# A change to a kernel

A Trainium2 kernel in raw Bass. Each change is traced through the code before it is run; then its result is given, and at the end why.

## The inputs

From the reference program:

~~~python
D_MODEL = 1024
BATCH = 1
SEQ = 2048
DEPTH = 1
GRID_W = 64
CTX_LEN = 256
DN_HEADS = 4
DN_HEAD_DIM = 128
DN_WIDTH = DN_HEADS * DN_HEAD_DIM
DN_CHUNK = 64
DN_CONV_W = 3
HY_WIDTH = 256
HY_BANDS = 16
HY_EMB = 1 + 2 * HY_BANDS
HY_ORDER = 64
HY_CONV_W = 3
HY_TARGET = 1e-2
HY_FAST = 0.3
HY_SLOW = 1.5
SC_WIDTH = 256
SC_CONV_W = 3
N_BRANCH = 3
A_COLS = 4 * DN_WIDTH + 4 * DN_HEADS
B_OFF = A_COLS
C_OFF = B_OFF + 3 * HY_WIDTH
G_OFF = C_OFF + 3 * SC_WIDTH
N_IN = G_OFF + N_BRANCH * D_MODEL
N_EXPERTS = 16
CAPACITY_FACTOR = 2
EXPERT_FF = 768
NORM_EPS = 1e-6
kernel_name = "hybrid_deltanet_hyena_shortconv_ecmoe_diffusion"
~~~

The reference program's inputs, by name, type and shape:

~~~text
x: float32 [1, 2048, 1024]
c: float32 [1, 1024]
ctx: float32 [1, 256, 1024]
c_ctx: float32 [1024]
ada_w: float32 [1, 1024, 6144]
ada_b: float32 [1, 6144]
norm1_g: float32 [1, 1024]
norm2_g: float32 [1, 1024]
w_in: float32 [1, 1024, 6672]
dn_conv_w: float32 [1, 3, 1536]
dn_a_log: float32 [1, 2, 4]
dn_dt_bias: float32 [1, 2, 4]
dn_norm_g: float32 [1, 128]
hy_conv_w: float32 [1, 3, 768]
hy_conv_b: float32 [1, 768]
hy_w1: float32 [1, 33, 64]
hy_b1: float32 [1, 64]
hy_w2: float32 [1, 64, 64]
hy_b2: float32 [1, 64]
hy_w3: float32 [1, 64, 512]
hy_freq: float32 [1, 64]
hy_d_bias: float32 [1, 256]
sc_conv_w: float32 [1, 3, 256]
w_branch_a: float32 [1, 512, 1024]
w_branch_b: float32 [1, 256, 1024]
w_branch_c: float32 [1, 256, 1024]
w_out: float32 [1, 1024, 1024]
router_w: float32 [1, 1024, 16]
exp_w_gate: float32 [1, 16, 1024, 768]
exp_w_up: float32 [1, 16, 1024, 768]
exp_w_down: float32 [1, 16, 768, 1024]
final_norm_g: float32 [1024]
~~~

## The kernel

This version passes the check below. Parts that the changes do not touch are left out, as marked.

~~~python
import math
from contextlib import ExitStack
import numpy as np
import concourse.bass as bass
from concourse import mybir
F32 = mybir.dt.float32
U32 = mybir.dt.uint32
ALU = mybir.AluOpType
ACT = mybir.ActivationFunctionType
AXX = mybir.AxisListType.X
ds = bass.ds
P = 128
D = 1024
KD = D // P
SEQ, CTX = 2048, 256
TOK = CTX + SEQ
TW = 512
NT = SEQ // TW
GRID_W = 64
HEADS, HD = 4, 128
# ... lines 21 to 32 left out
NE, CAP, FF = 16, 256, 768
# ... lines 34 to 38 left out
R_HYW, R_HYB, R_SCW, R_HYD, R_DNW, R_MLP = 41, 59, 65, 71, 73, 109
# ... lines 40 to 95 left out
def build(nc, A, out, stop=99):
    scr = lambda name, shape: nc.dram_tensor(name, shape, F32).ap()
# ... lines 98 to 105 left out
    mod_d = scr("mod_d", (1, 4 * D))
    x1_d, h2_d = scr("x1_d", (SEQ, D)), scr("h2_d", (SEQ, D + NE))
    with ExitStack() as top:
        used = []
        def sem(name):
            used.append(nc.alloc_semaphore(name))
            return used[-1]
        def recycle():
            nc.clear_and_free_semaphores(list(used))
            nc.all_engine_barrier()
            used.clear()
        def sbt(stack, name, shape, dt=F32):
            return stack.enter_context(nc.sbuf_tensor(name, shape, dt))
        PS = [top.enter_context(nc.psum_tensor(f"bank{i}", [P, 512], F32)) for i in range(8)]
# ... lines 120 to 124 left out
        epst = sbt(top, "epst", [P, 1])
# ... lines 126 to 136 left out
        with ExitStack() as st:
# ... lines 138 to 161 left out
            with nc.Block() as block:
# ... lines 163 to 203 left out
                def _(act):
# ... lines 205 to 237 left out
                    def scaled(g):
                        tiles = groups[g][0]
                        act.wait_ge(rstd_ok, g + 1)
                        for j in range(tiles // 2, tiles):
                            last = act.activation(rows_of(g)[:, j, :], rows_of(g)[:, j, :], ACT.Copy, scale=ss[:, g, j:j + 1])
                        last.then_inc(xn_act, 1)
                    def to_hT(g):
# ... lines 245 to 247 left out
                        for k in range(1, KD, 2):
                            act.wait_ge(xT_mm, g * KD + k + 1)
                            act.activation(h_of(k, off, tiles * P), PS[k % 4][:, 0:tiles * P], ACT.Identity,
                                           bias=sh1[:, k, s:s + 1], scale=gain1[:, k, s:s + 1]).then_inc(ev_act, 1)
# ... lines 252 to 277 left out
                def _(dve):
# ... lines 279 to 328 left out
                    bias = cols[:, R_ADAB:R_ADAB + 16].unsqueeze(2).to_broadcast([P, 16, 2])
# ... lines 330 to 335 left out
                    def scaled(g):
                        tiles = groups[g][0]
                        dve.wait_ge(rstd_ok, g + 1)
                        for j in range(tiles // 2):
                            last = dve.tensor_scalar(rows_of(g)[:, j, :], rows_of(g)[:, j, :], ss[:, g, j:j + 1], None, ALU.mult)
                        last.then_inc(xn_dve, 1)
# ... lines 342 to 439 left out
        with ExitStack() as st:
# ... lines 441 to 447 left out
            NMOD, AB = 8, 3
            ada2, acc, n2g, modb = sbt(st, "ada2", [P, 2, KD, 512]), sbt(st, "acc", [P, AB, 512]), sbt(st, "n2g", [P, D]), sbt(st, "modb", [P, 4, D])
# ... lines 450 to 470 left out
            with nc.Block() as block:
                @block.sync
                def _(sp):
# ... lines 474 to 476 left out
                    def store(g):
# ... lines 478 to 484 left out
                        if kind != 2:
                            dst = (qT_d, kT_d, None, sz_d)[kind]
# ... lines 487 to 489 left out
                        if kind in (1, 2):
                            r = turn_no[g]
                            dst = (None, kN_d, vN_d)[kind]
# ... lines 493 to 522 left out
                def _(pe):
# ... lines 524 to 543 left out
                    def turn(g):
                        r, n = turn_no[g], units[g][2]
                        if units[g][1] == 1:
                            pe.wait_ge(yn_ok, norm_no[g] + 1)
                        else:
                            pe.wait_ge(y_ok, g + 1)
                        if r >= 2:
                            pe.wait_ge(nat_ok, r - 1)
                        for j in range(width(n) // P):
                            last = pe.transpose(PS[6 + r % 2][:, j * P:(j + 1) * P], yb[:, g % YB, j * P:(j + 1) * P], eye[:, :])
                        last.then_inc(tr_mm, 1)
# ... lines 555 to 631 left out
                def _(dve):
# ... lines 633 to 655 left out
                    def normed(g):
                        q, w = norm_no[g], width(units[g][2])
                        scale = HD ** -0.5 if units[g][1] == 0 else 1.0
# ... lines 659 to 672 left out
                    def mod_out(b):
# ... lines 674 to 676 left out
                        dst = modb[:, b // 2, b % 2 * 512:(b % 2 + 1) * 512]
# ... lines 678 to 781 left out
        with ExitStack() as st:
# ... lines 783 to 788 left out
            S, R, V, O = big("S", 2), big("R", 2), big("V", 2), big("O", 4)
# ... lines 790 to 1109 left out
        with ExitStack() as st:
# ... lines 1111 to 1119 left out
            with nc.Block() as block:
# ... lines 1121 to 1128 left out
                def _(pe):
                    def turn(h, n):
                        pe.wait_ge(z_ok, h * NT + n + 1)
                        pe.wait_ge(znat_ok, h * NT + n + 1)
                        for j in range(4):
                            last = pe.transpose(PS[4 + n % 2][:, j * P:(j + 1) * P], tmp[:, n % 2, j * P:(j + 1) * P], eye[:, :])
                        last.then_inc(z_tr, 1)
# ... lines 1136 to 1150 left out
                def _(act):
# ... lines 1152 to 1154 left out
                    with act.Fori(0, 2) as h:
                        for u, (kind, n) in enumerate(kinds):
                            sl = slice(n * TW, (n + 1) * TW)
                            if kind == 5:
# ... lines 1159 to 1161 left out
                                act.activation(tm2[:, :], tmp[:, n % 2, :], ACT.Copy,
                                               scale=cols[:, ds(h + (R_SCW + 2), 1)]).then_inc(c1, 1)
# ... lines 1164 to 1167 left out
                            if kind < 3:
# ... lines 1169 to 1172 left out
                                dst = (x0T[:, ds(h, 1), sl].rearrange("p a t -> p (a t)"), x1s[:, sl], tmp[:, n % 2, :])[kind]
                                act.activation(dst, src, ACT.Identity, bias=cols[:, ds(h + (R_HYB + kind * 2), 1)],
                                               scale=cols[:, ds(h + (R_HYW + 6 + kind * 2), 1)]).then_inc(c1, 1)
# ... lines 1176 to 1199 left out
                def _(dve):
# ... lines 1201 to 1203 left out
                    with dve.Fori(0, 2) as h:
                        for u, (kind, n) in enumerate(kinds):
# ... lines 1206 to 1222 left out
                            else:
                                dst = (x0T[:, ds(h, 1), sl].rearrange("p a t -> p (a t)"), x1s[:, sl], tmp[:, n % 2, :])[kind]
# ... lines 1225 to 1308 left out
        with ExitStack() as st:
# ... lines 1310 to 1316 left out
            with nc.Block() as block:
# ... lines 1318 to 1360 left out
                def _(act):
# ... lines 1362 to 1377 left out
                    dst = fb_d.rearrange("r n k c -> (r n) (k c)")
# ... lines 1379 to 1458 left out
        TILES = SEQ // P
# ... lines 1460 to 1548 left out
        with ExitStack() as st:
            raw, S1, S2, S4 = sbt(st, "raw_w", [P, 2, KD, 2 * P]), *[sbt(st, n, [P, 4, P]) for n in ("S1", "S2", "S4")]
            T1, T2, T4 = [sbt(st, n, [P, 4, TW]) for n in ("T1", "T2", "T4")]
            bw = sbt(st, "bw", [P, KD, 2 * P])
            p1s, p5s, u2s = [sbt(st, n, [P, TW]) for n in ("p1s", "p5s", "u2s")]
            sg, mg = sbt(st, "sg_m", [P, 4, TW]), sbt(st, "mg", [P, 4, TW])
            raw_in, bw_in, mg_st = [sem("raw_in0"), sem("raw_in1")], [sem(f"bw_in{j}") for j in range(3)], [sem(f"mg_st{i}") for i in range(4)]
            p1_mm, p5_mm, c11_mm, u2_mm, c12_mm, u3_mm, c21_mm, o_mm = [sem(n) for n in ("p1_mm", "p5_mm", "c11_mm", "u2_mm", "c12_mm", "u3_mm", "c21_mm", "o_mm")]
            s1_ok, s2_ok, s3_ok, s4_ok = [sem(n) for n in ("s1_ok", "s2_ok", "s3_ok", "s4_ok")]
            t1_ok, t2_ok, t3_ok, t4_ok = [sem(n) for n in ("t1_ok", "t2_ok", "t3_ok", "t4_ok")]
            p1s_ok, p5s_ok, u2s_ok, c11_ok, c12_ok, c22_ok = [sem(n) for n in ("p1s_ok", "p5s_ok", "u2s_ok", "c11_ok", "c12_ok", "c22_ok")]
# ... lines 1560 to 1562 left out
            QP = NQ // 2
# ... lines 1564 to 1569 left out
            X, Y, Z = [lambda q, b=b: PS[b + 3 * (q % 2)] for b in range(3)]
            O = lambda q, i: PS[6 + i % 2]
            sums = lambda q: sum(1 for v in quads[:q] if v[2] > 0)
            with nc.Block() as block:
# ... lines 1574 to 1602 left out
                def _(pe):
                    def product(bank, lhs, rhs, first):
                        for k in range(4):
                            mm = pe.matmul(bank[:, :], lhs[:, k, :], rhs[:, k, :], start=first and k == 0, stop=k == 3, skip_group_check=not first)
                        return mm
                    def branch_product(q, i):
# ... lines 1609 to 1615 left out
                        for k in range(nk):
                            mm = pe.matmul(O(q, i)[:, :], bw[:, k0 + k, r * P:(r + 1) * P], src[:, k, (2 * p + c) * TW:(2 * p + c + 1) * TW],
                                           start=(k == 0), stop=(k == nk - 1))
                        mm.then_inc(o_mm, 1)
                    for q in range(NQ):
# ... lines 1621 to 1635 left out
                        pe.wait_ge(s2_ok, q + 1)
                        pe.wait_ge(t2_ok, p + 1)
                        pe.wait_ge(p1s_ok, q + 1)
                        product(X(q), S2, T2, False).then_inc(u2_mm, 1)
                        if q >= 1:
                            branch_product(q - 1, 1)
                        pe.wait_ge(s4_ok, q + 1)
                        pe.wait_ge(p5s_ok, q + 1)
                        product(Z(q), S4, t(p, 1, 1), False).then_inc(c12_mm, 1)
                        if q >= 1:
                            branch_product(q - 1, 2)
                        pe.wait_ge(s3_ok, q + 1)
                        pe.wait_ge(t3_ok, p + 1)
                        pe.wait_ge(u2s_ok, q + 1)
                        product(X(q), w(q, 1, 0), t(p, 0, 1), False).then_inc(u3_mm, 1)
                        if q >= 1:
                            branch_product(q - 1, 3)
                        pe.wait_ge(t4_ok, p + 1)
                        pe.wait_ge(c22_ok, q + 1)
                        product(X(q), w(q, 1, 1), T4, False).then_inc(c21_mm, 1)
# ... lines 1656 to 1658 left out
                def _(act):
                    def kept(dst, bank, mm, ok, q):
                        act.wait_ge(mm, q + 1)
                        act.activation(dst[:, :], bank[:, :], ACT.Copy).then_inc(ok, 1)
                    def gate(q, i, src, ok):
                        act.wait_ge(ok, q + 1)
                        act.activation(sg[:, i, :], src, ACT.Sigmoid).then_inc(sg_ok[i], 1)
                    for q in range(NQ):
                        if q >= 1:
                            act.wait_ge(c11_ok, q)
                        kept(p1s, X(q), p1_mm, p1s_ok, q)
                        if q >= 1:
                            act.wait_ge(c22_ok, q)
                        kept(p5s, Z(q), p5_mm, p5s_ok, q)
                        gate(q, 0, sg[:, 0, :], c11_ok)
                        if q >= 1:
                            act.wait_ge(c12_ok, q)
# ... lines 1676 to 1683 left out
                def _(dve):
                    def gated(q, i):
                        dve.wait_ge(o_mm, 4 * q + i + 1)
                        dve.wait_ge(sg_ok[i], q + 1)
                        if quads[q][2] == 0:
                            if q >= 3:
                                dve.wait_ge(mg_st[i], 16 * (q // 3))
                            dst = mg[:, i, :]
                        else:
                            dst = sg[:, i, :]
                        dve.tensor_tensor(dst, sg[:, i, :], O(q, i)[:, :], ALU.mult).then_inc(pr_ok[i], 1)
                    def summed(q, i, bank, mm, other, other_ok, ok):
                        dve.wait_ge(mm, q + 1)
                        dve.wait_ge(other_ok, q + 1)
                        if q >= 1:
                            dve.wait_ge(pr_ok[i], q)
                        if sums(q):
                            dve.wait_ge(add_ok[i], sums(q))
                        dve.tensor_tensor(sg[:, i, :], bank[:, :], other[:, :], ALU.add).then_inc(ok, 1)
                    def s1(q):
                        dve.wait_ge(raw_in[q % 2], 16 * (q // 2 + 1))
                        if q >= 1:
                            dve.wait_ge(p5_mm, q)
                        dve.tensor_tensor(S1[:, :, :], w(q, 1, 0), w(q, 1, 1), ALU.add).then_inc(s1_ok, 1)
                    def s2(q):
                        dve.wait_ge(s1_ok, q + 1)
                        if q >= 1:
                            dve.wait_ge(u2_mm, q)
                        dve.tensor_tensor(S2[:, :, :], S1[:, :, :], w(q, 0, 0), ALU.subtract).then_inc(s2_ok, 1)
                    def s3(q):
                        dve.wait_ge(s1_ok, q + 1)
                        dve.tensor_tensor(w(q, 1, 0), w(q, 0, 0), w(q, 1, 0), ALU.subtract).then_inc(s3_ok, 1)
                    def s4(q):
                        dve.wait_ge(s2_ok, q + 1)
                        if q >= 1:
                            dve.wait_ge(c12_mm, q)
                        dve.tensor_tensor(S4[:, :, :], w(q, 0, 1), S2[:, :, :], ALU.subtract).then_inc(s4_ok, 1)
                    def t1(p):
                        dve.wait_ge(p5_mm, QP * p)
                        dve.tensor_tensor(T1[:, :, :], t(p, 0, 1), t(p, 0, 0), ALU.subtract).then_inc(t1_ok, 1)
                    def t2(p):
                        dve.wait_ge(t1_ok, p + 1)
                        dve.wait_ge(u2_mm, QP * p)
                        dve.tensor_tensor(T2[:, :, :], t(p, 1, 1), T1[:, :, :], ALU.subtract).then_inc(t2_ok, 1)
                    def t3(p):
                        dve.wait_ge(t1_ok, p + 1)
                        dve.tensor_tensor(t(p, 0, 1), t(p, 1, 1), t(p, 0, 1), ALU.subtract).then_inc(t3_ok, 1)
                    def t4(p):
                        dve.wait_ge(t2_ok, p + 1)
                        dve.wait_ge(c21_mm, QP * p)
                        dve.tensor_tensor(T4[:, :, :], t(p, 1, 0), T2[:, :, :], ALU.subtract).then_inc(t4_ok, 1)
                    s1(0)
# ... lines 1736 to 1740 left out
                    for q in range(NQ + 1):
                        turn = q == QP - 1
                        if q >= 1:
                            gated(q - 1, 0)
                        if q % QP == 0 and q < NQ:
                            t4(q // QP)
                        if q < NQ:
                            summed(q, 0, Y(q), c11_mm, p1s, p1s_ok, c11_ok)
                        if q + 1 < NQ:
                            s1(q + 1)
# ... lines 1751 to 1753 left out
                        if turn:
                            t1(1)
                        if q >= 1:
                            gated(q - 1, 1)
                        if q < NQ:
                            summed(q, 1, Z(q), c12_mm, u2s, u2s_ok, c12_ok)
                        if q + 1 < NQ:
                            s2(q + 1)
                        if turn:
                            t2(1)
                        if q >= 1:
                            gated(q - 1, 2)
                        if q + 1 < NQ:
                            s4(q + 1)
                        if q < NQ:
                            summed(q, 2, X(q), u3_mm, p5s, p5s_ok, c22_ok)
                        if turn:
                            t3(1)
                        if q >= 1:
                            gated(q - 1, 3)
                @block.gpsimd
                def _(pool):
                    for q in range(NQ):
                        if quads[q][2] == 0:
                            continue
                        for i in range(4):
                            pool.wait_ge(pr_ok[i], q + 1)
                            pool.tensor_tensor(mg[:, i, :], mg[:, i, :], sg[:, i, :], ALU.add).then_inc(add_ok[i], 1)
        if stop == 12:
            return
        yst.close()
        PH.close()
        fst = top.enter_context(ExitStack())
        aff = sbt(fst, "aff", [P, TILES, NE])
        rt = sbt(fst, "rt", [P, N_RT])
        rt_in, mb_in = sem("rt_in"), sem("mb_in")
# ... lines 1790 to 1806 stand in the diff
                    def load_mt(m):
                        sp.dma_start(mt[:, m % 2], mg_d[:, :, m * 2 * P:(m + 1) * 2 * P].rearrange("k p t -> p k t")).then_inc(mt_in[m % 2], 16)
# ... lines 1809 to 1845 stand in the diff
                            pe.wait_ge(h2_cp, t)
                        for k in range(KD):
                            last = pe.transpose(PS[4 + k // 4][:, k % 4 * P:(k % 4 + 1) * P], h2[:, t % HB, k * P:(k + 1) * P], eye[:, :])
                        last.then_inc(h2_tr, 1)
                    def route(t):
                        pe.wait_ge(h2_cp, t + 1)
                        if t == 0:
                            pe.wait_ge(rw_in, 32)
                        if t >= 1:
                            pe.wait_ge(ex_ok, t)
# ... lines 1856 to 1889 stand in the diff
                            dve.wait_ge(h2_st[t % HB], 16 * (t // HB))
# ... lines 1891 to 1921 stand in the diff
                            act.wait_ge(lg_mm, t - 1)
# ... lines 1923 to 1954 stand in the diff
            affS, votes = sbt(st, "affS", [P, 2, P]), sbt(st, "votes", [P, 1])
            cand, up, full = sbt(st, "cand", [P, 3, 1], U32), sbt(st, "up", [P, 1], U32), sbt(st, "full", [P, 1], U32)
            thrB, cnt = sbt(st, "thrB", [P, P]), sbt(st, "cnt", [P, 4])
            need, zsum = sbt(st, "need", [P, NE]), sbt(st, "zsum", [P, 16])
            slotu, digu, digf = sbt(st, "slotu", [P, TILES, NE], U32), sbt(st, "digu", [P, 2, TILES, NE], U32), sbt(st, "digf", [P, 2, TILES, NE])
            affS_tr, affS_ok, c0_ok, voted, vote_mm, full_ok, pair_ok, cand_ok = sem("affS_tr"), sem("affS_ok"), sem("c0_ok"), sem("voted"), sem("vote_mm"), sem("full_ok"), sem("pair_ok"), sem("cand_ok")
            thrB_ok, thr_tr, cnt_ok, cntB_ok, mask_ok, pos_mm, d_ch = sem("thrB_ok"), sem("thr_tr"), sem("cnt_ok"), sem("cntB_ok"), sem("mask_ok"), sem("pos_mm"), sem("d_ch")
            hot_ok, list_mm, z_ch, spread_ok, idx_mm, slots_ok, aff_st = sem("hot_ok"), sem("list_mm"), sem("z_ch"), sem("spread_ok"), sem("idx_mm"), sem("slots_ok"), sem("aff_st")
            wgu = sbt(st, "wgu", [P, 2, 2, KD, FF])
            wd = sbt(st, "wd", [P, FT, D])
            xe, xeT = sbt(st, "xe", [P, 2, 2, D + NE]), sbt(st, "xeT", [P, 2, KD, CAP])
            hid, sgm, gm1 = sbt(st, "hid_e", [P, FT, CAP]), sbt(st, "sgm", [P, 2, CAP]), sbt(st, "gm1", [P, 2, CAP])
            ye = sbt(st, "ye", [P, 2, D])
# ... lines 1968 to 1973 left out
            mask = hid[:, 0:2, :].rearrange("p g (t e) -> p g t e", e=NE)
            least, slot, chosen = [hid[:, r, :].rearrange("p (t e) -> p t e", e=NE) for r in (2, 3, 4)]
# ... lines 1976 to 1978 left out
            with nc.Block() as block:
                @block.sync
                def _(sp):
                    sp.dma_start(h2_d[:, D:D + NE].rearrange("(t p) e -> p t e", p=P), aff[:, :, :]).then_inc(aff_st, 16)
                    with sp.Fori(0, NE // 2) as i:
# ... lines 1984 to 1991 left out
                def _(dve):
# ... lines 1993 to 2001 left out
                    def threshold():
# ... lines 2003 to 2006 left out
                        for i in range(BITS):
# ... lines 2008 to 2011 left out
                            dve.tensor_scalar(hits[:, 0:2, :], affS[:, :, :], c.bitcast(F32), 0.0, ALU.is_ge, ALU.add, accum_out=votes[:, :]).then_inc(voted, 1)
# ... lines 2013 to 2020 left out
                    def slots():
                        thr = cand[:, BITS % 3, :].bitcast(F32)
                        dve.tensor_copy(thrB[:, :], thr.to_broadcast([P, P])).then_inc(thrB_ok, 1)
                        for g, op in enumerate((ALU.is_gt, ALU.is_equal)):
                            for h in range(2):
                                dve.tensor_scalar(hits[:, 2 * g + h, :], affS[:, h, :], thr, 0.0, op, ALU.add, accum_out=cnt[:, 2 * g + h:2 * g + h + 1]).then_inc(cnt_ok, 1)
                        dve.wait_ge(cnt_ok, 4)
                        dve.tensor_copy(cntB[:, :, :], cnt[:, :].unsqueeze(2).to_broadcast([P, 4, P])).then_inc(cntB_ok, 1)
                        dve.wait_ge(thr_tr, 1)
                        limit = PS[2][:, 0:NE].unsqueeze(1).to_broadcast([P, TILES, NE])
                        for g, op in enumerate((ALU.is_gt, ALU.is_equal)):
                            dve.tensor_tensor(mask[:, g], aff[:, :, :], limit, op).then_inc(mask_ok, 1)
# ... lines 2033 to 2043 left out
                        link(dve.scalar_tensor_tensor(slot[:, :, :], chosen[:, :, :], -2.0 * CAP, slot[:, :, :], ALU.mult, ALU.add))
                        link(dve.tensor_scalar(slotu[:, :, :], slot[:, :, :], 2.0 * CAP, None, ALU.add))
# ... lines 2046 to 2048 left out
                    def one_hot(g):
# ... lines 2050 to 2052 left out
                        index = rt[:, T_IDX:T_IDX + TILES].unsqueeze(2).to_broadcast([P, TILES, 8])
# ... lines 2054 to 2057 left out
                    def listed(g):
# ... lines 2059 to 2065 left out
                        dve.tensor_reduce(zsum[:, :], own[:, :, :].rearrange("p e b -> p b e"), AXX, ALU.add).then_inc(z_ch, 1)
                        dve.wait_ge(z_ch, 2 * g + 2)
                        dve.tensor_tensor(spread[:, :, :], row, zsum[:, :].unsqueeze(1).to_broadcast([P, 8, 16]), ALU.mult).then_inc(spread_ok, 1)
# ... lines 2069 to 2077 left out
                    with dve.Fori(0, NE // 2) as i:
                        for b in range(2):
# ... lines 2080 to 2086 left out
                            for m in range(4):
                                j, c = m // 2, m % 2
                                dve.wait_ge(dn_mm, at * 4 + m + 1)
                                g2 = modb[:, 3, c * 512:(c + 1) * 512]
                                dve.scalar_tensor_tensor(ye[:, j, c * 512:(c + 1) * 512], PS[6 + c][:, :], xe[:, b, j, ds(at + D, 1)], g2,
                                                         ALU.mult, ALU.mult).then_inc(ye_ok, 1)
                @block.scalar
                def _(act):
                    def to_sbuf(at, b):
                        for k2 in range(KD // 2):
                            act.wait_ge(xe_tr, at * 4 + k2 + 1)
                            act.activation(xeT[:, b, 2 * k2:2 * k2 + 2, :].rearrange("p k t -> p (k t)"), PS[k2][:, :], ACT.Copy).then_inc(xe_cp, 1)
                    def expert(i, b, more):
# ... lines 2100 to 2102 left out
                            act.wait_ge(gs_ok, at * FT + f + 1)
                            act.activation(sgm[:, f % 2, :], PS[4 + f % 2][:, 0:CAP], ACT.Sigmoid).then_inc(sg_ok, 1)
                        if more:
                            to_sbuf(at + 1, 1 - b)
                    to_sbuf(0, 0)
                    with act.Fori(0, NE // 2 - 1) as i:
                        for b in range(2):
                            expert(i, b, True)
                    expert(NE // 2 - 1, 0, True)
                    expert(NE // 2 - 1, 1, False)
                @block.tensor
                def _(pe):
                    def threshold():
# ... lines 2116 to 2122 stand in the diff
                    def slots():
                        pe.wait_ge(thrB_ok, 1)
                        pe.transpose(PS[2][:, 0:P], thrB[:, :], eye[:, :]).then_inc(thr_tr, 1)
                        pe.wait_ge(cntB_ok, 1)
                        for g in range(2):
                            for h in range(2):
                                pe.matmul(PS[3 + g][:, 0:17 * NE], cntB[:, 2 * g + h, :], rt[:, (T_E0, T_E1)[h]:(T_E0, T_E1)[h] + 17 * NE], start=(h == 0), stop=False)
                        for g in range(2):
                            pe.wait_ge(mask_ok, g + 1)
                            pe.matmul(PS[3 + g][:, 0:TILES * NE], rt[:, T_SU:T_SU + P], mask[:, g].rearrange("p t e -> p (t e)"), start=False, stop=True).then_inc(pos_mm, 1)
                    def lists(g):
                        pe.wait_ge(hot_ok, 32 * g + 32)
# ... lines 2135 to 2140 left out
                    def turn(i, b, at):
                        pe.wait_ge(xe_in[b], i * 32 + 32)
                        for k2 in range(KD // 2):
                            for k in (2 * k2, 2 * k2 + 1):
                                for j in range(2):
                                    last = pe.transpose(PS[k2][:, (k % 2 * 2 + j) * P:(k % 2 * 2 + j + 1) * P], xe[:, b, j, k * P:(k + 1) * P], eye[:, :])
                            last.then_inc(xe_tr, 1)
                    def expert(i, b, more):
# ... lines 2149 to 2158 left out
                        if more:
                            turn(i + b, 1 - b, at + 1)
# ... lines 2161 to 2177 left out
                    turn(0, 0, 0)
                    lists(1)
                    with pe.Fori(0, NE // 2 - 1) as i:
                        for b in range(2):
                            expert(i, b, True)
                    expert(NE // 2 - 1, 0, True)
                    expert(NE // 2 - 1, 1, False)
                @block.gpsimd
                def _(pool):
# ... lines 2187 to 2196 left out
                    with pool.Fori(0, NE // 2) as i:
                        for b in range(2):
                            at = i * 2 + b
                            gather(ds((at + 1) % NE, 1), 1 - b, at + 2)
                            for j in range(2):
                                pool.wait_ge(ye_ok, at * 4 + j * 2 + 2)
                                plainly(pool)
                                pool.indirect_dma_start(x1_d, bass.IndirectOffsetOnAxis(idc[:, b, j:j + 1], 0), ye[:, j, :], None,
                                                        compute_op=ALU.add).then_inc(ye_st, 16)
                            pool.wait_ge(ye_st, at * 32 + 32)
                            pool.sem_inc(ye_free, 1)
                    pool.wait_ge(xe_in[0], 32 * (NE // 2 + 1))
        if stop == 15:
            return
        with ExitStack() as st:
# ... lines 2212 to 2214 left out
            with nc.Block() as block:
# ... lines 2216 to 2229 left out
                def _(act):
                    act.preload_act_table_set("natural_log_exp_and_others")
                    def square(t):
# ... lines 2233 to 2235 left out
                        act.activation(sqf[:, t % 2, :], x1b[:, t, :], ACT.Square, accum_out=sf[:, t, :]).then_inc(n_sq, 1)
                    square(0)
                    for t in range(TILES):
                        act.wait_ge(n_sq, t + 1)
                        act.activation(sf[:, t, :], sf[:, t, :], ACT.Ln, bias=epst[:, 0:1], scale=1.0 / D).then_inc(n_ln, 1)
# ... lines 2241 to 2243 left out
                        act.activation(sf[:, t, :], sf[:, t, :], ACT.Exp, scale=-0.5).then_inc(n_rt, 1)
# ... lines 2245 to 2259 left out
~~~

## The check

Each version is built for the chip and then run in the instruction-level simulator with its race detector on. The run must end, and the outputs must be finite and agree with the reference within bounds. A version can fail by a data race, a semaphore race, a deadlock, NaN or inf, wrong values, a read of memory that it has not written, or a refusal by the build. The simulator fills memory that was never written with NaN and refuses most reads of bytes that still belong to an earlier tile.

## Change 1, to the kernel above

~~~diff
--- before.py
+++ after.py
@@ -1790,17 +1790,30 @@
         fgb = sbt(fst, "fgb", [P, D])
         modb = sbt(fst, "mods", [P, 4, D])
         with ExitStack() as st:
-            XB, HB = 3, 3
+            XB, HB, NP = 4, 3, TILES // 2
             wo, rw = sbt(st, "wo", [P, KD, D]), sbt(st, "rw", [P, KD, NE])
+            S1, S2, S4 = [sbt(st, n, [P, 4, P]) for n in ("S1_o", "S2_o", "S4_o")]
+            T1, T2, T4 = [sbt(st, n, [P, 4, 512]) for n in ("T1_o", "T2_o", "T4_o")]
+            p1s, p5s, u2s = [sbt(st, n, [P, 512]) for n in ("p1s_o", "p5s_o", "u2s_o")]
             mt = sbt(st, "mt", [P, 2, KD, 2 * P])
             xt, x1 = sbt(st, "xt", [P, 2, D]), sbt(st, "x1", [P, XB, D])
             sqx, h2, h2T = sbt(st, "sqx", [P, D]), sbt(st, "h2", [P, HB, D]), sbt(st, "h2T", [P, 2, KD, P])
             s1 = sbt(st, "s1", [P, XB, 1])
             mx, sm = sbt(st, "mx", [P, 2, 1]), sbt(st, "sm", [P, 2, 1])
             wo_in, rw_in, mt_in, xt_in = [sem("wo_in0"), sem("wo_in1")], sem("rw_in"), [sem("mt_in0"), sem("mt_in1")], [sem("xt_in0"), sem("xt_in1")]
-            wo_mm, g_ok, x1_ok, x1_st, h2_st = sem("wo_mm"), sem("g_ok"), sem("x1_ok"), [sem(f"x1_st{b}") for b in range(XB)], [sem(f"h2_st{b}") for b in range(HB)]
+            x1_st, h2_st = [sem(f"x1_st{b}") for b in range(XB)], [sem(f"h2_st{b}") for b in range(HB)]
+            p1_mm, p5_mm, c11_mm, u2_mm, c12_mm, u3_mm, c21_mm = [sem(n + "_o") for n in ("p1_mm", "p5_mm", "c11_mm", "u2_mm", "c12_mm", "u3_mm", "c21_mm")]
+            s1_ok, s2_ok, s3_ok, s4_ok = [sem(n + "_o") for n in ("s1_ok", "s2_ok", "s3_ok", "s4_ok")]
+            b11_ok, b12_ok, b21_ok, b22_ok, t1_ok, t2_ok, t3_ok, t4_ok = [sem(n + "_o") for n in ("b11_ok", "b12_ok", "b21_ok", "b22_ok", "t1_ok", "t2_ok", "t3_ok", "t4_ok")]
+            p1s_ok, p5s_ok, u2s_ok, c11_ok, c12_ok, c22_ok, c21_ok, xa_ok = [sem(n + "_o") for n in ("p1s_ok", "p5s_ok", "u2s_ok", "c11_ok", "c12_ok", "c22_ok", "c21_ok", "xa_ok")]
             s_sq, s_ln, s_rt, hm_ok, h2_ok, h2_tr, h2_cp = sem("s_sq"), sem("s_ln"), sem("s_rt"), sem("hm_ok"), sem("h2_ok"), sem("h2_tr"), sem("h2_cp")
             lg_mm, mx_ch, ex_ok, rc_ch, aff_ok = sem("lg_mm"), sem("mx_ch"), sem("ex_ok"), sem("rc_ch"), sem("aff_ok")
+            X, Y, Z = lambda m: PS[m % 2], PS[2], PS[3]
+            def a(m, r, c):
+                return mt[:, m % 2, 4 * c:4 * c + 4, r * P:(r + 1) * P]
+            def b(r, c):
+                return wo[:, 4 * r:4 * r + 4, c * 512:(c + 1) * 512]
+            half = lambda v, t, c: v[:, c * 512:(c + 1) * 512]
             with nc.Block() as block:
                 @block.sync
                 def _(sp):
@@ -1809,37 +1822,39 @@
                     def load_xt(t):
                         sp.dma_start(xt[:, t % 2], A["x"][0, t * P:(t + 1) * P, :]).then_inc(xt_in[t % 2], 16)
                     w = A["w_out"][0].rearrange("(k p) c -> p k c", p=P)
+                    sp.dma_start(modb[:, :, :].rearrange("p a b -> p (a b)"), mod_d.to_broadcast([P, 4 * D])).then_inc(mb_in, 16)
                     load_mt(0)
                     for c in range(2):
                         sp.dma_start(wo[:, :, c * 512:(c + 1) * 512], w[:, :, c * 512:(c + 1) * 512]).then_inc(wo_in[c], 16)
+                    load_mt(1)
                     load_xt(0)
-                    sp.dma_start(modb[:, :, :].rearrange("p a b -> p (a b)"), mod_d.to_broadcast([P, 4 * D])).then_inc(mb_in, 16)
                     load_xt(1)
-                    load_mt(1)
                     sp.dma_start(rw[:, :, :], A["router_w"][0].rearrange("(k p) c -> p k c", p=P)).then_inc(rw_in, 16)
                     sp.dma_start(fgb[:, :], A["final_norm_g"].unsqueeze(0).to_broadcast([P, D])).then_inc(rw_in, 16)
                     sp.dma_start(rt[:, :], A["t_rt"]).then_inc(rt_in, 16)
                     for t in range(TILES):
-                        sp.wait_ge(x1_ok, t + 1)
+                        m = t // 2
+                        sp.wait_ge(xa_ok, t + 1)
+                        if t % 2:
+                            sp.wait_ge(c21_ok, m + 1)
                         sp.dma_start(x1_d[t * P:(t + 1) * P, :], x1[:, t % XB, :]).then_inc(x1_st[t % XB], 16)
                         if t + 2 < TILES:
                             load_xt(t + 2)
-                        if t % 2 == 1 and t // 2 + 2 < TILES // 2:
-                            sp.wait_ge(wo_mm, 2 * t + 2)
-                            load_mt(t // 2 + 2)
+                        if t % 2 and m + 2 < NP:
+                            load_mt(m + 2)
                         sp.wait_ge(h2_ok, t + 1)
                         sp.dma_start(h2_d[t * P:(t + 1) * P, 0:D], h2[:, t % HB, :]).then_inc(h2_st[t % HB], 16)
-                    for b in range(XB):
-                        sp.wait_ge(x1_st[b], 16 * len(range(b, TILES, XB)))
-                    for b in range(HB):
-                        sp.wait_ge(h2_st[b], 16 * len(range(b, TILES, HB)))
+                    sp.wait_ge(rt_in, 16)
+                    for q in range(XB):
+                        sp.wait_ge(x1_st[q], 16 * len(range(q, TILES, XB)))
+                    for q in range(HB):
+                        sp.wait_ge(h2_st[q], 16 * len(range(q, TILES, HB)))
                 @block.tensor
                 def _(pe):
-                    def out_half(t, c):
-                        for k in range(KD):
-                            last = pe.matmul(PS[2 * (t % 2) + c][:, :], mt[:, t // 2 % 2, k, t % 2 * P:(t % 2 + 1) * P], wo[:, k, c * 512:(c + 1) * 512],
-                                             start=(k == 0), stop=(k == KD - 1))
-                        last.then_inc(wo_mm, 1)
+                    def product(bank, lhs, rhs, first):
+                        for k in range(4):
+                            mm = pe.matmul(bank[:, :], lhs[:, k, :], rhs[:, k, :], start=first and k == 0, stop=k == 3, skip_group_check=not first)
+                        return mm
                     def turn(t):
                         pe.wait_ge(h2_ok, t + 1)
                         if t >= 1:
@@ -1856,34 +1871,84 @@
                         for k in range(KD):
                             last = pe.matmul(PS[6][:, 0:NE], h2T[:, t % 2, k, :], rw[:, k, :], start=(k == 0), stop=(k == KD - 1))
                         last.then_inc(lg_mm, 1)
-                    for t in range(TILES + 2):
-                        if t < TILES:
-                            if t % 2 == 0:
-                                pe.wait_ge(mt_in[t // 2 % 2], 16 * (t // 4 + 1))
-                            if t >= 2:
-                                pe.wait_ge(g_ok, 2 * t - 2)
-                            if t == 0:
-                                pe.wait_ge(wo_in[0], 16)
-                            out_half(t, 0)
-                        if t >= 2:
-                            route(t - 2)
-                        if t < TILES:
-                            if t == 0:
-                                pe.wait_ge(wo_in[1], 16)
-                            out_half(t, 1)
-                        if 1 <= t <= TILES:
-                            turn(t - 1)
+                    for m in range(NP):
+                        pe.wait_ge(mt_in[m % 2], 16 * (m // 2 + 1))
+                        if m == 0:
+                            pe.wait_ge(b11_ok, 1)
+                        if m >= 2:
+                            pe.wait_ge(c21_ok, m - 1)
+                        product(X(m), a(m, 0, 0), b(0, 0), True).then_inc(p1_mm, 1)
+                        if m == 0:
+                            pe.wait_ge(t1_ok, 1)
+                        pe.wait_ge(s1_ok, m + 1)
+                        if m >= 1:
+                            pe.wait_ge(c12_ok, m)
+                        product(Z, S1, T1, True).then_inc(p5_mm, 1)
+                        if m >= 1:
+                            turn(2 * m - 2)
+                            pe.wait_ge(c11_ok, m)
+                        if m == 0:
+                            pe.wait_ge(b21_ok, 1)
+                        product(Y, a(m, 0, 1), b(1, 0), True).then_inc(c11_mm, 1)
+                        if m == 0:
+                            pe.wait_ge(t2_ok, 1)
+                        pe.wait_ge(s2_ok, m + 1)
+                        pe.wait_ge(p1s_ok, m + 1)
+                        product(X(m), S2, T2, False).then_inc(u2_mm, 1)
+                        if m >= 1:
+                            turn(2 * m - 1)
+                        if m == 0:
+                            pe.wait_ge(b22_ok, 1)
+                        pe.wait_ge(s4_ok, m + 1)
+                        pe.wait_ge(p5s_ok, m + 1)
+                        product(Z, S4, b(1, 1), False).then_inc(c12_mm, 1)
+                        if m >= 1:
+                            route(2 * m - 2)
+                        if m == 0:
+                            pe.wait_ge(t3_ok, 1)
+                        pe.wait_ge(s3_ok, m + 1)
+                        pe.wait_ge(u2s_ok, m + 1)
+                        product(X(m), a(m, 1, 0), b(0, 1), False).then_inc(u3_mm, 1)
+                        if m >= 1:
+                            route(2 * m - 1)
+                        if m == 0:
+                            pe.wait_ge(t4_ok, 1)
+                        pe.wait_ge(c22_ok, m + 1)
+                        product(X(m), a(m, 1, 1), T4, False).then_inc(c21_mm, 1)
+                    for t in (TILES - 2, TILES - 1):
+                        turn(t)
+                        route(t)
                 @block.vector
                 def _(dve):
-                    def gated(t, c):
-                        if (t, c) == (0, 0):
-                            dve.wait_ge(mb_in, 16)
-                        dve.wait_ge(wo_mm, 2 * t + c + 1)
-                        if c == 0 and t >= XB:
+                    def weighted(r, c, ok):
+                        dve.wait_ge(wo_in[c], 16)
+                        dve.tensor_tensor(b(r, c), b(r, c), modb[:, 0, c * 512:(c + 1) * 512].unsqueeze(1).to_broadcast([P, 4, 512]), ALU.mult).then_inc(ok, 1)
+                    def summed(m, r, c, bank, mm, other, other_ok, ok):
+                        t = 2 * m + r
+                        dve.wait_ge(mm, m + 1)
+                        dve.wait_ge(other_ok, m + 1)
+                        if t >= XB:
                             dve.wait_ge(x1_st[t % XB], 16 * (t // XB))
                             dve.wait_ge(hm_ok, t - XB + 1)
-                        dve.tensor_tensor(x1[:, t % XB, c * 512:(c + 1) * 512], PS[2 * (t % 2) + c][:, :], modb[:, 0, c * 512:(c + 1) * 512],
-                                          ALU.mult).then_inc(g_ok, 1)
+                        dve.tensor_tensor(half(x1[:, t % XB], t, c), bank[:, :], other[:, :], ALU.add).then_inc(ok, 1)
+                    def sum1(m):
+                        dve.wait_ge(mt_in[m % 2], 16 * (m // 2 + 1))
+                        if m >= 1:
+                            dve.wait_ge(p5_mm, m)
+                        dve.tensor_tensor(S1[:, :, :], a(m, 1, 0), a(m, 1, 1), ALU.add).then_inc(s1_ok, 1)
+                    def sum2(m):
+                        dve.wait_ge(s1_ok, m + 1)
+                        if m >= 1:
+                            dve.wait_ge(u2_mm, m)
+                        dve.tensor_tensor(S2[:, :, :], S1[:, :, :], a(m, 0, 0), ALU.subtract).then_inc(s2_ok, 1)
+                    def sum3(m):
+                        dve.wait_ge(s1_ok, m + 1)
+                        dve.tensor_tensor(a(m, 1, 0), a(m, 0, 0), a(m, 1, 0), ALU.subtract).then_inc(s3_ok, 1)
+                    def sum4(m):
+                        dve.wait_ge(s2_ok, m + 1)
+                        if m >= 1:
+                            dve.wait_ge(c12_mm, m)
+                        dve.tensor_tensor(S4[:, :, :], a(m, 0, 1), S2[:, :, :], ALU.subtract).then_inc(s4_ok, 1)
                     def scaled(t):
                         dve.wait_ge(s_rt, t + 1)
                         if t >= HB:
@@ -1891,31 +1956,70 @@
                             dve.wait_ge(h2_tr, t - HB + 1)
                         dve.scalar_tensor_tensor(h2[:, t % HB, :], x1[:, t % XB, :], s1[:, t % XB, :], modb[:, 2, :], ALU.mult, ALU.mult).then_inc(hm_ok, 1)
                     def softmax(t):
-                        b = t % 2
+                        q = t % 2
                         dve.wait_ge(lg_mm, t + 1)
-                        dve.reduce_max(mx[:, b, :], PS[6][:, 0:NE], axis=AXX).then_inc(mx_ch, 1)
+                        dve.reduce_max(mx[:, q, :], PS[6][:, 0:NE], axis=AXX).then_inc(mx_ch, 1)
                         dve.wait_ge(mx_ch, t * 2 + 1)
-                        dve.tensor_scalar(mx[:, b, :], mx[:, b, :], -1.0, None, ALU.mult).then_inc(mx_ch, 1)
+                        dve.tensor_scalar(mx[:, q, :], mx[:, q, :], -1.0, None, ALU.mult).then_inc(mx_ch, 1)
                         dve.wait_ge(ex_ok, t + 1)
-                        dve.reciprocal(sm[:, b, :], sm[:, b, :]).then_inc(rc_ch, 1)
+                        dve.reciprocal(sm[:, q, :], sm[:, q, :]).then_inc(rc_ch, 1)
                         dve.wait_ge(rc_ch, t + 1)
-                        dve.tensor_scalar(aff[:, t, :], aff[:, t, :], sm[:, b, :], None, ALU.mult).then_inc(aff_ok, 1)
-                    for t in range(TILES + 2):
-                        if t < TILES:
-                            gated(t, 0)
-                        if t >= 2:
-                            softmax(t - 2)
-                        if t < TILES:
-                            gated(t, 1)
-                        if t < TILES:
-                            scaled(t)
+                        dve.tensor_scalar(aff[:, t, :], aff[:, t, :], sm[:, q, :], None, ALU.mult).then_inc(aff_ok, 1)
+                    dve.wait_ge(mb_in, 16)
+                    weighted(0, 0, b11_ok)
+                    sum1(0)
+                    weighted(0, 1, b12_ok)
+                    dve.wait_ge(b11_ok, 1)
+                    dve.wait_ge(b12_ok, 1)
+                    dve.tensor_tensor(T1[:, :, :], b(0, 1), b(0, 0), ALU.subtract).then_inc(t1_ok, 1)
+                    weighted(1, 0, b21_ok)
+                    sum2(0)
+                    weighted(1, 1, b22_ok)
+                    dve.wait_ge(b22_ok, 1)
+                    dve.wait_ge(t1_ok, 1)
+                    dve.tensor_tensor(T2[:, :, :], b(1, 1), T1[:, :, :], ALU.subtract).then_inc(t2_ok, 1)
+                    sum4(0)
+                    sum3(0)
+                    dve.tensor_tensor(b(0, 1), b(1, 1), b(0, 1), ALU.subtract).then_inc(t3_ok, 1)
+                    dve.wait_ge(b21_ok, 1)
+                    dve.wait_ge(t2_ok, 1)
+                    dve.tensor_tensor(T4[:, :, :], b(1, 0), T2[:, :, :], ALU.subtract).then_inc(t4_ok, 1)
+                    for m in range(NP):
+                        if m >= 1:
+                            scaled(2 * m - 1)
+                        summed(m, 0, 0, Y, c11_mm, p1s, p1s_ok, c11_ok)
+                        if m + 1 < NP:
+                            sum1(m + 1)
+                            sum3(m + 1)
+                        summed(m, 0, 1, Z, c12_mm, u2s, u2s_ok, c12_ok)
+                        if m + 1 < NP:
+                            sum2(m + 1)
+                        if m >= 1:
+                            softmax(2 * m - 2)
+                        summed(m, 1, 1, X(m), u3_mm, p5s, p5s_ok, c22_ok)
+                        if m + 1 < NP:
+                            sum4(m + 1)
+                        scaled(2 * m)
+                        if m >= 1:
+                            softmax(2 * m - 1)
+                        t = 2 * m + 1
+                        dve.wait_ge(xt_in[1], 16 * (m + 1))
+                        summed(m, 1, 0, X(m), c21_mm, half(xt[:, 1], t, 0), mt_in[0], c21_ok)
+                    scaled(TILES - 1)
+                    softmax(TILES - 2)
+                    softmax(TILES - 1)
                 @block.scalar
                 def _(act):
                     act.preload_act_table_set("natural_log_exp_and_others")
+                    def kept(dst, bank, mm, used, ok, m):
+                        act.wait_ge(mm, m + 1)
+                        if m >= 1:
+                            act.wait_ge(used, m)
+                        act.activation(dst[:, :], bank[:, :], ACT.Copy).then_inc(ok, 1)
                     def exponent(t):
-                        b = t % 2
+                        q = t % 2
                         act.wait_ge(mx_ch, t * 2 + 2)
-                        act.activation(aff[:, t, :], PS[6][:, 0:NE], ACT.Exp, bias=mx[:, b, :], accum_out=sm[:, b, :]).then_inc(ex_ok, 1)
+                        act.activation(aff[:, t, :], PS[6][:, 0:NE], ACT.Exp, bias=mx[:, q, :], accum_out=sm[:, q, :]).then_inc(ex_ok, 1)
                     def to_sbuf(t):
                         act.wait_ge(h2_tr, t + 1)
                         if t >= 2:
@@ -1923,32 +2027,55 @@
                         act.activation(h2T[:, t % 2, 0:4, :].rearrange("p k t -> p (k t)"), PS[4][:, :], ACT.Copy)
                         act.activation(h2T[:, t % 2, 4:8, :].rearrange("p k t -> p (k t)"), PS[5][:, :], ACT.Copy).then_inc(h2_cp, 1)
                     def rms(t):
-                        b = t % XB
-                        act.wait_ge(x1_ok, t + 1)
-                        act.activation(sqx[:, :], x1[:, b, :], ACT.Square, accum_out=s1[:, b, :]).then_inc(s_sq, 1)
+                        q = t % XB
+                        act.wait_ge(xa_ok, t + 1)
+                        if t % 2:
+                            act.wait_ge(c21_ok, t // 2 + 1)
+                        if t >= 1:
+                            act.wait_ge(s_sq, t)
+                        act.activation(sqx[:, :], x1[:, q, :], ACT.Square, accum_out=s1[:, q, :]).then_inc(s_sq, 1)
                         act.wait_ge(s_sq, t + 1)
-                        act.activation(s1[:, b, :], s1[:, b, :], ACT.Ln, bias=epst[:, 0:1], scale=1.0 / D).then_inc(s_ln, 1)
+                        act.activation(s1[:, q, :], s1[:, q, :], ACT.Ln, bias=epst[:, 0:1], scale=1.0 / D).then_inc(s_ln, 1)
                         act.wait_ge(s_ln, t + 1)
-                        act.activation(s1[:, b, :], s1[:, b, :], ACT.Exp, scale=-0.5).then_inc(s_rt, 1)
-                    for t in range(TILES + 2):
-                        if t >= 2:
-                            exponent(t - 2)
-                        if 1 <= t <= TILES:
-                            to_sbuf(t - 1)
-                        if t < TILES:
-                            rms(t)
+                        act.activation(s1[:, q, :], s1[:, q, :], ACT.Exp, scale=-0.5).then_inc(s_rt, 1)
+                    for m in range(NP):
+                        kept(p1s, X(m), p1_mm, c11_ok, p1s_ok, m)
+                        kept(p5s, Z, p5_mm, c22_ok, p5s_ok, m)
+                        if m >= 1:
+                            to_sbuf(2 * m - 2)
+                        kept(u2s, X(m), u2_mm, c12_ok, u2s_ok, m)
+                        if m >= 1:
+                            to_sbuf(2 * m - 1)
+                            exponent(2 * m - 2)
+                        rms(2 * m)
+                        if m >= 1:
+                            exponent(2 * m - 1)
+                        rms(2 * m + 1)
+                    for t in (TILES - 2, TILES - 1):
+                        to_sbuf(t)
+                        exponent(t)
                 @block.gpsimd
                 def _(pool):
-                    pool.wait_ge(mb_in, 16)
-                    for t in range(TILES):
-                        b = t % XB
-                        pool.wait_ge(g_ok, 2 * t + 2)
-                        pool.wait_ge(xt_in[t % 2], 16 * (t // 2 + 1))
-                        pool.tensor_tensor(x1[:, b, :], x1[:, b, :], xt[:, t % 2, :], ALU.add).then_inc(x1_ok, 1)
+                    def shifted(t):
                         pool.wait_ge(hm_ok, t + 1)
                         pool.tensor_tensor(h2[:, t % HB, :], h2[:, t % HB, :], modb[:, 1, :], ALU.add).then_inc(h2_ok, 1)
+                    pool.wait_ge(mb_in, 16)
+                    for m in range(NP):
+                        for t, ok in ((2 * m, c12_ok), (2 * m + 1, c22_ok)):
+                            q = t % XB
+                            pool.wait_ge(ok, m + 1)
+                            pool.wait_ge(xt_in[t % 2], 16 * (m + 1))
+                            if t % 2 == 0:
+                                pool.wait_ge(c11_ok, m + 1)
+                                pool.tensor_tensor(x1[:, q, :], x1[:, q, :], xt[:, 0, :], ALU.add).then_inc(xa_ok, 1)
+                            else:
+                                pool.tensor_tensor(half(x1[:, q], t, 1), half(x1[:, q], t, 1), half(xt[:, 1], t, 1), ALU.add).then_inc(xa_ok, 1)
+                            if t >= 1:
+                                shifted(t - 1)
+                    shifted(TILES - 1)
         if stop == 13:
             return
+        recycle()
         idxP = sbt(fst, "idxP", [P, 2, NE], U32)
         with ExitStack() as st:
             BITS = 30
@@ -2116,7 +2243,6 @@
                         for h in range(2):
                             last = pe.transpose(PS[0][:, h * P:(h + 1) * P], aff[:, h * 8:(h + 1) * 8, :].rearrange("p t e -> p (t e)"), eye[:, :])
                         last.then_inc(affS_tr, 1)
-                        pe.wait_ge(rt_in, 16)
                         for i in range(BITS):
                             pe.wait_ge(voted, i + 1)
                             pe.matmul(PS[1][:, 0:1], rt[:, T_BLK:T_BLK + P], votes[:, :], start=True, stop=True).then_inc(vote_mm, 1)
~~~

### Trace

1. The hunks, in order.
   - Allocation: XB goes 3 to 4, NP = 8. New S1/S2/S4, T1/T2/T4, p1s/p5s/u2s and about 24 more semaphores. X is PS[0]/PS[1], Y is PS[2], Z is PS[3]; `a`, `b` and `half` are views.
   - Sync: loads reordered, with `mb_in` first. Stores wait `xa_ok` and, for odd t, `c21_ok`; `rt_in` is waited here.
   - Tensor: the direct product becomes seven products per pair m, with `turn` and `route` between them.
   - Vector: `wo` is weighted by modb row 0, the S and T sums are formed, and `summed` writes x1.
   - Scalar: `kept` copies banks; `rms`, `to_sbuf` and `exponent` are re-ordered.
   - Gpsimd: the residual add is keyed on `c12_ok`/`c22_ok`; `shifted(t-1)` follows the add of t.
   - After the phase: `recycle()` is added, and the later PE wait on `rt_in` goes.

2. Names and algebra. Does `X, Y, Z = lambda m: PS[m % 2], PS[2], PS[3]` parse as intended? A lambda body ends at the comma, so the result is a function and two banks. The sums are S1 = A21+A22, S2 = S1−A11, S3 = A11−A21, S4 = A12−S2, T1 = B12−B11, T2 = B22−T1, T3 = B22−B12, T4 = B21−T2. X runs A11·B11, +S2·T2, +S3·T3, +A22·T4. Z runs S1·T1, +S4·B22. C11 = Y+p1s, C12 = Z+u2s, C22 = X+p5s, and C21 = X after the fourth product. All four are right, and each receives x once: the pool adds the whole even tile and half 1 of the odd tile, while `c21_ok`'s sum adds half 0 of the odd tile.

3. Space. New bytes per partition: S 3×2048 = 6144, T 3×8192 = 24576, kept copies 3×2048 = 6144, x1 +4096, together 40960. The phase's own large tiles are wo 32, mt 16, xt 8, x1 16, sqx 4, h2 12, h2T 8 and the 36 KiB of new tiles, plus modb 16 and fgb 4, about 152 KiB. This is far from the roughly 208 KiB usable that the Trainium skill gives (SBUF). The top-level tiles and rt are not all printed.

4. Setup on the vector engine. Is T1 formed before the weighted halves land? It follows `dve.wait_ge(b11_ok, 1)` and `dve.wait_ge(b12_ok, 1)`. T3 overwrites b(0,1) after `t1_ok` was waited. T4 follows `b21_ok` and `t2_ok`. PE waits `b11_ok`, `t1_ok`, `b21_ok`, `t2_ok`, `b22_ok`, `t3_ok` and `t4_ok` at m = 0. All ordered.

5. Banks. Does a product overwrite a bank still being read? X(m) for m ≥ 2 waits `c21_ok >= m-1`; u2 waits `p1s_ok`, u3 waits `u2s_ok`, and the c21 product waits `c22_ok`. Z waits `c12_ok >= m`, then `p5s_ok`. Y waits `c11_ok >= m`. The accumulating products have start False after a read of the partial sum; the Trainium skill (PSUM) allows a synchronised read in the middle of a group. No second group opens in X(m) or Z meanwhile.

6. The odd wait `mt_in[0]` in the last `summed`. At m it needs m+1, at most 8. The vector engine has already seen at least 16 from `sum1(0)`, so the wait is always met and adds nothing; no in-flight increment decides it.

7. First trip, m = 0. PE: p1, p5, c11, u2, c12, u3, c21; no `turn`, no `route`. ACT: p1s, p5s, u2s, then `rms(0)`. DVE: c11, sum1(1), sum3(1), c12, sum2(1), c22, sum4(1), then `scaled(0)`, which needs `s_rt >= 1`.
   Pool t = 0: `c12_ok >= 1`, `xt_in[0] >= 16`, `c11_ok >= 1`, add, `xa_ok` = 1. `rms(0)` then runs and `scaled(0)` raises `hm_ok` to 1. Pool t = 1: `c22_ok >= 1`, `xt_in[1] >= 16`, add of half 1, `xa_ok` = 2, then `shifted(0)`: `h2_ok` = 1. DVE c21: `c21_ok` = 1. `rms(1)` has `xa_ok` 2 and `c21_ok` 1 and raises `s_rt` to 2. This trip finishes.

8. Second trip, m = 1, on PE. p1(1) and p5(1) pass (`s1_ok` 2, `c12_ok` 1). `turn(0)` needs `h2_ok >= 1`, which is met. c11(1) and u2(1) follow. Then comes
   `if m >= 1: turn(2 * m - 1)`,
   that is `turn(1)`, whose first line is `pe.wait_ge(h2_ok, t + 1)`, so `h2_ok >= 2`. Only after it stands `product(Z, S4, b(1, 1), False).then_inc(c12_mm, 1)`.

9. Who raises `h2_ok` to 2? Only `shifted` raises it, and `shifted(1)` is the second call. DVE's `scaled(1)` at the top of m = 1 does give `hm_ok` = 2, so that side is ready. On the pool, however, `shifted(t - 1)` sits inside the inner loop after the add of t. `shifted(1)` therefore belongs to t = 2, behind `pool.wait_ge(ok, m + 1)` with ok = `c12_ok` and m = 1, so `c12_ok >= 2`.

10. Who raises `c12_ok` to 2? DVE's `summed(1, 0, 1, Z, c12_mm, u2s, u2s_ok, c12_ok)`, which first waits `c12_mm >= 2`. `c12_mm` = 2 comes from the second Z product, which PE issues after `turn(1)`. The circle is: PE at `h2_ok >= 2`, pool at `c12_ok >= 2`, DVE at `c12_mm >= 2`, back to PE.

11. Can anything open the circle? The pool's instructions are in program order, and its wait stands before `shifted(1)`. The matmul behind a PE wait cannot run ahead: the Trainium skill (TensorE) says only LDWEIGHTS is pulled forward, and matmuls stay in program order. No other printed line increments `h2_ok` or `c12_ok`. Had the pool done `shifted(1)` at the end of the first pair, the wait would be met; in the code it does not. `turn(0)` escapes because `shifted(0)` comes with t = 1. The circle depends on no timing.

12. Remaining places. `load_mt(m+2)` waits `c21_ok >= m+1`, after every PE read of that slot and, through `s3_ok` and `s4_ok`, every vector read. `sum2(m+1)` follows c12's sum, whose product waited `s4_ok`, so S2 is free. `load_xt(2)` follows `xa_ok` 1, and `load_xt(3)` follows both `xa_ok` 2 and `c21_ok` 1. `recycle()` clears `rt_in`, and the one printed later PE wait on it is removed; sync waits it within the phase. The left-out later lines cannot be checked, and execution does not reach them.

13. Weighing. No race, illegal operand or space fault was found in setup or in the first pair. The circle in steps 8 to 10 is met on every schedule at m = 1, with PE, pool and DVE waiting on each other, so the forecast is that the run stops there in a deadlock, before any output value can be compared.

Verdict before the run: it deadlocks (chance of passing: 3 in 100).

### Result

The version deadlocked.

~~~text
DeadlockException: Deadlock detected!
simulate(): machine quiescent with 9 timeline(s) still parked — deadlock:
  Core 0: PL waits for DVE, DVE waits for PE, PE waits for PL.
  The program has branches, so an instruction said to be still to come may never run.
  Core 0: PL is stuck at I-13612 (EventSemaphore, just before kernel.py:2070): c12_ok_o (Sem200) is 1 and must be >= 2. DVE I-12936 (TensorTensor, kernel.py:1933) would add 1, but comes 1 instruction after I-12935, where DVE is stuck; 6 more instructions would add to it.
  Core 0: DVE is stuck at I-12935 (EventSemaphore, just before kernel.py:1933): c12_mm_o (Sem181) is 1 and must be >= 2. PE I-12317 (Matmult, kernel.py:1856) would add 1, but comes 13 instructions after I-12303, where PE is stuck; 6 more instructions would add to it.
  Core 0: PE is stuck at I-12303 (EventSemaphore, just before kernel.py:1863): h2_ok (Sem208) is 1 and must be >= 2. PL I-13615 (TensorTensor, kernel.py:2061) would add 1, but comes 2 instructions after I-13612, where PL is stuck; 14 more instructions would add to it.
  Core 0: SP is stuck at I-12136 (DMACopy, kernel.py:1846): h2_ok (Sem208) is 1 and must be >= 2. PL I-13615 (TensorTensor, kernel.py:2061) would add 1, but comes 2 instructions after I-13612, where PL is stuck; 14 more instructions would add to it.
  Core 0: ACT is stuck at I-13349 (Activation, kernel.py:2027): h2_tr (Sem209) is 1 and must be >= 2. PE I-12311 (Matmult, kernel.py:1863) would add 1, but comes 8 instructions after I-12
~~~

## Trying a fix

Steps 8 to 10 found this circle: PL at c12_ok_o 1 of 2, DVE at c12_mm_o 1 of 2, PE at h2_ok 1 of 2 in turn(1). A repair must let shifted(1) run before the wait for c12_ok; moving it there leaves the order on PE unchanged.

~~~diff
--- before.py
+++ after.py
@@ -2064,4 +2064,6 @@
                         for t, ok in ((2 * m, c12_ok), (2 * m + 1, c22_ok)):
                             q = t % XB
+                            if t >= 1:
+                                shifted(t - 1)
                             pool.wait_ge(ok, m + 1)
                             pool.wait_ge(xt_in[t % 2], 16 * (m + 1))
@@ -2071,6 +2073,4 @@
                             else:
                                 pool.tensor_tensor(half(x1[:, q], t, 1), half(x1[:, q], t, 1), half(xt[:, 1], t, 1), ALU.add).then_inc(xa_ok, 1)
-                            if t >= 1:
-                                shifted(t - 1)
                     shifted(TILES - 1)
         if stop == 13:
~~~

shifted(2m-1) now needs only scaled(2m-1), which DVE issues before summed(m, 0, 0). shifted(2m) needs scaled(2m), which depends on the even add and not on the odd one, so no circle returns, including in the tail. Waits on buffers keep their counts and no space is added. Trips after the first were never run, so hidden races, the left-out code after recycle() and the rounding of the seven products near routing thresholds remain the risk. Chance of passing: 77 in 100.

The patched version passed the check.

The pass confirms that the new Pool order opens the circle and that the check finds no second fault behind it; the patched version was not run on a chip. It cures the fault. It also puts `shifted(2m)` before the odd add, which the cure did not need: the odd add now stands behind the wait for `hm_ok` of the even tile.
"A repair must" is too strong: `turn(1)` could stand after the Z product on PE. "Trips after the first were never run": PE, DVE and ACT had entered m = 1.

## Why change 1 failed

The rule comes from the code: each engine takes its own waits in order, so work that PE awaits may not stand behind a wait for a product that PE issues later. In the passing kernel Pool shifted tile t in the trip that added it, on `g_ok` counts whose products PE issued before `turn(t)`.

A chip should hang too, since the circle rests only on semaphore counts and on the order within each engine; this was not run.

The trace in hindsight. Steps 8 to 10 decided it and hold. Step 7's first trip also agrees with the counts in the message. The pass of the patched version, which alters only the Pool order, settles for the check that no further fault lies in the new sums, banks or space. Step 3 could not add the top-level tiles and step 12 left the later lines open; neither bears on the finding.

To carry over. When a change interleaves another stage's work between the products of a new pipeline, follow each wait on each engine at least through the second trip, and check that the work waited for does not stand, directly or through other engines, behind a wait for something that the waiting engine issues only after its own wait.
